# A change to a kernel

A Trainium2 kernel in Tile for eight cores. Each change is traced through the code before it is run; then its result is given, and at the end why.

## The inputs

From the reference program:

~~~python
D_MODEL = 1024
BATCH = 1
SEQ = 128
DEPTH = 2
DEC_BATCH = 1
DEC_SEQ = 256
PAST_LEN = 128
GRID_W = 64
N_EVEN = (DEPTH + 1) // 2
N_ODD = DEPTH // 2
CONV_DIM = 512
CONV_K = 3
POOL_WINDOWS = (2, 4, 8, 16)
N_POOL = 4
POOL_DIM = 512
POOL_GROUP = POOL_DIM // N_POOL
EVEN_IN = 3 * CONV_DIM + POOL_DIM
EVEN_MIX = CONV_DIM + POOL_DIM
N_HEADS = 8
QK_NOPE = 128
QK_ROPE = 64
QK_HEAD = QK_NOPE + QK_ROPE
V_DIM = 128
Q_RANK = 384
KV_RANK = 256
ROPE_THETA = 10000.0
Q_BLOCK = 128
FNET_GROUPS = 4
FNET_GROUP_DIM = 64
FNET_DIM = FNET_GROUPS * FNET_GROUP_DIM
ODD_IN = Q_RANK + KV_RANK + QK_ROPE + FNET_DIM
ODD_MIX = N_HEADS * V_DIM + FNET_DIM
D_FF = 2816
N_EXPERTS = 8
TOP_K = 2
D_FF_EXPERT = 1792
ALPHA = (2 * DEPTH) ** 0.25
BETA = (8 * DEPTH) ** -0.25
LN_EPS = 1e-5
RMS_EPS = 1e-6
kernel_name = "hybrid_diffusion_prefix_trunk_step"
~~~

The reference program's inputs, by name, type and shape, before any split over the cores:

~~~text
x_prompt: bfloat16 [1, 128, 1024]
x_sample: bfloat16 [1, 256, 1024]
cache_ckv: bfloat16 [1, 1, 128, 256]
cache_kpe: bfloat16 [1, 1, 128, 64]
c: bfloat16 [1, 1024]
c_ctx: bfloat16 [1024]
ada_w: bfloat16 [2, 1024, 6144]
ada_b: bfloat16 [2, 6144]
ln_g: bfloat16 [2, 2, 1024]
ln_b: bfloat16 [2, 2, 1024]
ev_w_in: bfloat16 [1, 1024, 2048]
ev_conv_w: bfloat16 [1, 3, 512]
ev_pool_w: bfloat16 [1, 4, 128, 128]
ev_pool_scale: bfloat16 [1, 512]
ev_w_out: bfloat16 [1, 1024, 1024]
ffn_w_gate: bfloat16 [1, 1024, 2816]
ffn_w_up: bfloat16 [1, 1024, 2816]
ffn_w_down: bfloat16 [1, 2816, 1024]
od_w_in: bfloat16 [1, 1024, 960]
od_q_norm: bfloat16 [1, 384]
od_kv_norm: bfloat16 [1, 256]
od_w_q_b: bfloat16 [1, 384, 1536]
od_w_kv_b: bfloat16 [1, 256, 2048]
od_fnet_w: bfloat16 [1, 256, 256]
od_w_out: bfloat16 [1, 1280, 1024]
moe_router: bfloat16 [1, 1024, 8]
moe_w_gate: bfloat16 [1, 8, 1024, 1792]
moe_w_up: bfloat16 [1, 8, 1024, 1792]
moe_w_down: bfloat16 [1, 8, 1792, 1024]
~~~

## The kernel

This version passes the check below. Parts that the changes do not touch are left out, as marked.

~~~python
import numpy as np
import ml_dtypes
from concourse import mybir
import concourse.bass as bass
BF = mybir.dt.bfloat16
H = mybir.dt.float16
F32 = mybir.dt.float32
I32 = mybir.dt.int32
AF = mybir.ActivationFunctionType
ALU = mybir.AluOpType
AX = mybir.AxisListType
GROUPS = [list(range(8))]
ALPHA = float(4 ** 0.25)
LN_EPS = 1e-5
RMS_EPS = 1e-6
LNEXP = "natural_log_exp_and_others"
SILU = "silu_and_others"
SYNC = mybir.DependencyInfo(mybir.DependencyClass.Sync, mybir.DependencyReason.DATA)
NOSYNC = mybir.DependencyInfo(mybir.DependencyClass.NoSync, mybir.DependencyReason.DATA)
SCALE = float(192 ** -0.5)
PAIR = ("core_a", "core_b")
ALL8 = ("core_a", "core_b", "hbm")
CAPS = (64, 96, 128, 160, 192)
NC = len(CAPS)
ARMS = [(a, b) for a in CAPS for b in CAPS] + [(384, 384)]
NP = 16
NS = 32
NT = 48
def input_shard_spec():
    return {
        "ada_w": (None, ALL8, None),
        "c": (None, ALL8),
        "c_ctx": (ALL8,),
        "ev_conv_w": (None, None, ALL8),
        "ffn_w_gate": (None, None, ALL8),
        "ffn_w_up": (None, None, ALL8),
        "ffn_w_down": (None, ALL8, None),
        "od_w_q_b": (None, None, ALL8),
        "od_w_kv_b": (None, None, ALL8),
        "moe_w_gate": (None, PAIR, None, "hbm"),
        "moe_w_up": (None, PAIR, None, "hbm"),
        "moe_w_down": (None, PAIR, "hbm", None),
    }
def _constants():
# ... lines 45 to 73 left out
    for r in range(8):
        w = (2, 4, 8, 16)[r // 2]
        def band(L):
            m = np.zeros((L, L))
            for q in range(L):
                lo, hi = max(q - w // 2, 0), min(q + w // 2, L)
                m[lo:hi, q] = 1.0 / (hi - lo)
                m[q, q] -= 1.0
            return m
# ... lines 83 to 85 left out
        same = seq[:, None] == seq[None, own]
        L = np.where(seq[None, own] == 1, 256.0, 128.0)
        th = 2 * np.pi * np.outer(pos, pos[own]) / L
        dc = np.where(same, np.cos(th) / np.sqrt(L), 0.0)
        ds = np.where(same, -np.sin(th) / np.sqrt(L), 0.0)
# ... lines 91 to 97 left out
def kernel(tc, ins, outs):
    nc = tc.nc
    common_np, per_np = _constants()
    common_d = nc.inline_tensor(common_np, name="k_common")
    per_d = nc.inline_tensor(per_np, name="k_per")
    with tc.sbuf_pool(name="w", bufs=1) as wp, tc.psum_pool(name="ps", bufs=7) as pp, tc.psum_pool(name="psw", bufs=1) as pw:
        _body(tc, nc, ins, outs, wp, pp, pw, common_d, per_d)
def _body(tc, nc, ins, outs, wp, pp, pw, common_d, per_d):
    stack = []
    def open_pool(name):
        cm = tc.sbuf_pool(name=name, bufs=1, reuse_waits="tile")
        stack.append((cm, cm.__enter__()))
    def close_pool():
        stack.pop()[0].__exit__(None, None, None)
    def T(shape, dt, name, tag=None):
        return stack[-1][1].tile(shape, dt, name=name, tag=tag or name)
    def W0(shape, name, tag=None):
        return T(shape, BF, name, tag)
    def W(shape, name, dt=BF):
        return wp.tile(shape, dt, name=name)
    def PS(name, dt=F32):
        return pp.tile([128, 512 if dt == F32 else 1024], dt, name="ps_" + name, tag="ps")
    mm = nc.tensor.matmul
    idle = wp.tile([128, 512], BF, name="idle")
    nc.gpsimd.memset(idle[:], 0.5)
    idle_ps = pw.tile([128, 512], F32, name="idle_ps")
    def keep_warm(n, after=None):
        for i in range(n):
            m = mm(idle_ps[:], lhsT=idle[:, 0:128], rhs=idle[:], start=True, stop=True)
            if i == 0 and after is not None:
                tc.add_manual_dep(m.ins, after.ins.name, SYNC, reason="warm")
    tt = nc.vector.tensor_tensor
    window = {"ev": None}
    def dma(out, in_):
        i = nc.sync.dma_start(out, in_)
        if window["ev"] is not None:
            tc.add_manual_dep(i.ins, window["ev"].ins.name, SYNC, reason="load window")
        return i
    def open_window(ev):
        window["ev"] = ev
    def bc(ap2, n):
        p, c = ap2.shape
        return ap2.unsqueeze(2).to_broadcast([p, c, n])
    def bm(ap2, n):
        p, t = ap2.shape
        return ap2.unsqueeze(1).to_broadcast([p, n, t])
    table = {"last": None, "users": [], "set": None}
    def use_table(name, after=None):
        if table["set"] == name:
            return
        load = nc.scalar.preload_act_table_set(name)
        if after is not None:
            tc.add_manual_dep(load.ins, after.ins.name, SYNC, reason="table order")
        if table["last"] is not None:
            tc.add_manual_dep(load.ins, table["last"].ins.name, NOSYNC, reason="table order")
        for u in table["users"]:
            tc.add_manual_dep(load.ins, u.ins.name, NOSYNC, reason="table order")
        table.update(last=load, users=[], set=name)
    def act_in_set(name, out, in_, func, **kw):
        use_table(name)
        i = nc.scalar.activation(out, in_, func, **kw)
        tc.add_manual_dep(i.ins, table["last"].ins.name, NOSYNC, reason="table order")
        table["users"].append(i)
        return i
# ... lines 162 to 165 left out
    def rsqrt(x, eps):
        if table_after[0] is not None:
            use_table(LNEXP, table_after[0][0])
        act_in_set(LNEXP, x, x, AF.Ln, bias=eps_t[:, eps : eps + 1])
        act_in_set(LNEXP, x, x, AF.Exp, scale=-0.5)
# ... lines 171 to 176 left out
    SEQS = ((0, 0, NP), (1, NP, NT))
    open_pool("layer0")
    pid = nc.sync.partition_id()
    cond_raw = T([128, 2], BF, "cond_raw")
    dma(cond_raw[:, 0:1], ins["c_ctx"].rearrange("(p o) -> p o", o=1))
    dma(cond_raw[:, 1:2], ins["c"].rearrange("o p -> p o"))
    ada = W0([128, 2, 6144], "ada")
    dma(ada[:, 0, 0:2048], ins["ada_w"][0, :, 0:2048])
    com = W([128, 8 * 128 + 384], "com")
    dma(com[:, 0:128], common_d[:, 0:128])
    vec = W0([128, 128], "vec")
    vec2 = W0([73, 128], "vec2")
    dma(vec[:96], ins["ada_b"].rearrange("l (b p) -> (l b) p", p=128))
    conv_t = W0([64, 3], "conv_t")
    dma(conv_t[:], ins["ev_conv_w"][0].rearrange("k c -> c k"))
    xall = W0([128, 3, 1024], "xall", "r1")
    dma(xall[:, 0, :], ins["x_prompt"][0])
    dma(xall[:, 1:3, :], ins["x_sample"][0].rearrange("(t p) d -> p t d", p=128))
    w_in = W0([128, 8, 256], "w_in")
    per = W([128, 640 + 8 * NT + NT + 16], "per")
    xown = W0([NT, 1024], "xown")
    pool_w = W0([128, 4, 128], "pool_w")
    ev_out = W0([128, 8, 1024], "ev_out")
    f_gate = W0([128, 8, 352], "f_gate")
    f_up = W0([128, 8, 352], "f_up")
    f_down = W0([128, 3, 1024], "f_down")
    od_in = W([128, 8, 1024], "od_in")
    fnw = W([128, 2, 256], "fnw")
# ... lines 205 to 214 left out
    def load_first():
        wi = ins["ev_w_in"][0].rearrange("(k p) f -> p k f", p=128)
        for slot, base in enumerate((0, 512, 1024, 1536)):
            dst = (128, 64, 0, 192)[slot]
            dma(w_in[:, :, dst : dst + 64], wi[:, :, bass.ds(pid * 64 + base, 64)])
        per_src = per_d[bass.ds(pid, 1)].rearrange("a p f -> (a p) f")
        dma(per[:, 0:640], per_src[:, 0:640])
        dma(com[:, 128:256], common_d[:, 128:256])
        dma(pool_w[:], ins["ev_pool_w"][0].rearrange("g (p f) d -> (g p) f d", f=4))
        dma(xown[:NP], ins["x_prompt"][0, bass.ds(pid * NP, NP), :])
        dma(xown[NP:], ins["x_sample"][0, bass.ds(pid * NS, NS), :])
        dma(vec2[0:32], ins["ln_g"].rearrange("l h (b p) -> (l h b) p", p=128))
        dma(vec2[32:64], ins["ln_b"].rearrange("l h (b p) -> (l h b) p", p=128))
        dma(vec2[64:68], ins["ev_pool_scale"].rearrange("o (b p) -> (o b) p", p=128))
        dma(vec2[68:71], ins["od_q_norm"].rearrange("o (b p) -> (o b) p", p=128))
        dma(vec2[71:73], ins["od_kv_norm"].rearrange("o (b p) -> (o b) p", p=128))
        dma(ada[:, 0, 2048:6144], ins["ada_w"][0, :, 2048:6144])
        dma(ev_out[:, 4:8, :], ins["ev_w_out"][0, 512:1024, :].rearrange("(f p) d -> p f d", p=128))
        dma(ev_out[:, 0:4, :], ins["ev_w_out"][0, 0:512, :].rearrange("(p f) d -> p f d", f=4))
    def load_ffn():
        dma(f_gate[:], ins["ffn_w_gate"][0].rearrange("(k p) f -> p k f", p=128))
        dma(f_up[:], ins["ffn_w_up"][0].rearrange("(k p) f -> p k f", p=128))
        dma(f_down[:, 0:2, :], ins["ffn_w_down"][0, 0:256, :].rearrange("(b p) d -> p b d", p=128))
        dma(f_down[:96, 2, :], ins["ffn_w_down"][0, 256:352, :])
    def load_odd():
        dma(od_in[:, :, 0:960], ins["od_w_in"][0].rearrange("(k p) f -> p k f", p=128))
        dma(com[:, 256:1408], common_d[:, 256:1408])
        dma(per[:, 640:], per_d[bass.ds(pid, 1)].rearrange("a p f -> (a p) f")[:, 640:])
        dma(fnw[:], ins["od_fnet_w"][0].rearrange("(b p) f -> p b f", p=128))
        dma(wq[:, :, 0:192], ins["od_w_q_b"][0].rearrange("(k p) f -> p k f", p=128))
        dma(wkv[:], ins["od_w_kv_b"][0].rearrange("(k p) f -> p k f", p=128))
        dma(cache[:, 0:256], ins["cache_ckv"][0, 0])
        dma(cache[:, 256:320], ins["cache_kpe"][0, 0])
        dma(cache[:, 320:384], ins["cache_kpe"][0, 0])
        dma(router[:], ins["moe_router"][0].rearrange("(k p) e -> p k e", p=128))
    def load_gate_up(h):
        for k in (slice(0, 4), slice(4, 8)):
            dma(m_gate[:, h, k, :], mg[:, h, k, :])
            dma(m_up[:, h, k, :], mu[:, h, k, :])
    ident = com[:, 0:128]
# ... lines 255 to 268 left out
    onehot = per[:, 640 + 9 * NT : 640 + 9 * NT + 16].rearrange("p (e x) -> p e x", e=2)
    def collective(out_ap, in_ap, repeat=None, rearrange=None, sizes=None):
        with tc.collective(replica_groups=GROUPS, shared_outs=[out_ap], sems=1) as cc:
            (recv,) = cc.sems
            inc = cc.remote_dma_broadcast_einops(
                out_ap, in_ap, remote_sem=recv, repeat=repeat, rearrange=rearrange, sizes=sizes
            )
            cc.wait_inc(recv, inc, acquire=[out_ap])
            return cc.last_trigger
    sig = T([128, 2], F32, "sig")
# ... lines 279 to 286 left out
    last_part = [None]
    last_mod = [None]
    def mod_part(tag, b0, b1):
        n = b1 - b0
        ps = PS("mod" + tag)
        for b in range(b0, b1):
            l, o = divmod(b, 48)
            mm(ps[:, (b - b0) * 2 : (b - b0) * 2 + 2], lhsT=ada[:, l, o * 128 : (o + 1) * 128], rhs=cond[:], start=True, stop=True)
        part = T([128, n * 2], F32, "mpart" + tag)
        last_part[0] = nc.vector.tensor_copy(part[:], ps[:, : n * 2])
        return part
    def mod_sum(got, b0, b1):
        red = modT[:, b0:b1, :].rearrange("p b c -> p (b c)")
        nc.vector.tensor_reduce(red, got[:].rearrange("p r f -> p f r"), axis=AX.X, op=ALU.add)
        tt(modT[:, b0:b1, :], modT[:, b0:b1, :], bc(bias_t[:, b0:b1], 2), op=ALU.add)
    def modulation(tag, b0, b1):
        part = mod_part(tag, b0, b1)
        got = T([128, 8, (b1 - b0) * 2], F32, "mgot" + tag)
        last_mod[0] = collective(got[:], part[:], repeat="R p f -> S p R f")
        mod_sum(got, b0, b1)
        return last_part[0]
# ... lines 308 to 310 left out
    keep_warm(3, last_part[0])
    def mod(l, j):
        return modT[:, l * 48 + j * 8 : l * 48 + j * 8 + 8, :]
    xT = T([128, 8, 384], H, "xT", "r2")
# ... lines 315 to 323 left out
    hT = T([128, 8, 384], H, "hT")
# ... lines 325 to 332 left out
    for k in range(8):
        mm(ps_a[:, :384], lhsT=w_in[:, k, 0:128], rhs=hT[:, k, :], start=(k == 0), stop=(k == 7))
    for k in range(8):
        mm(ps_b[:64, :384], lhsT=w_in[:, k, 128:192], rhs=hT[:, k, :], start=(k == 0), stop=(k == 7))
    for t in range(3):
        for k in range(8):
            mm(ps_u[:, t * 64 : (t + 1) * 64], lhsT=hT[:, k, t * 128 : (t + 1) * 128], rhs=w_in[:, k, 192:256], start=(k == 0), stop=(k == 7))
    gpad = T([64, 388], H, "gpad")
    nc.gpsimd.memset(gpad[:], 0.0)
    uc_s = T([64, 384], F32, "uc_s")
    ub_s = T([64, 384], F32, "ub_s")
    nc.scalar.copy(uc_s[:], ps_a[0:64, :384])
    nc.scalar.copy(ub_s[:], ps_a[64:128, :384])
    tt(gpad[:, 1:129], ps_b[:64, 0:128], uc_s[:, 0:128], op=ALU.mult)
    tt(gpad[:, 130:386], ps_b[:64, 128:384], uc_s[:, 128:384], op=ALU.mult)
# ... lines 348 to 355 left out
    yy = T([64, 8, 2, NT], H, "yy")
# ... lines 357 to 361 left out
    ps_p = PS("pool")
    mm(ps_p[:64, 0:128], lhsT=up[:, 0, :], rhs=band_p, start=True, stop=True)
    mm(ps_p[:64, 128:384], lhsT=up[:, 1, :], rhs=band_s[:, 0, :], start=True, stop=False)
    mm(ps_p[:64, 128:384], lhsT=up[:, 2, :], rhs=band_s[:, 1, :], start=False, stop=True)
    nc.scalar.copy(yp[:, :, 0:NP], ps_p[:64, 0:128].rearrange("p (r t) -> p r t", r=8))
    ev_yp = nc.scalar.copy(yp[:, :, NP:], ps_p[:64, 128:384].rearrange("p (r t) -> p r t", r=8))
    yy_all = T([128, 4, 2, NT], H, "yy_all")
    ya_all, yp_all = yy_all[:, :, 0, :], yy_all[:, :, 1, :]
    part_b = mod_part("b", 16, 48)
    got_b = T([128, 8, 64], F32, "mgotb")
    with tc.collective(replica_groups=GROUPS, shared_outs=[got_b[:], yy_all[:]], sems=2) as cc:
        inc = cc.remote_dma_broadcast_einops(got_b[:], part_b[:], remote_sem=cc.sems[0], repeat="R p f -> S p R f")
        cc.wait_inc(cc.sems[0], inc, acquire=[got_b[:]])
        inc = cc.remote_dma_broadcast_einops(
            yy_all[:].rearrange("p j c t -> p j (c t)"), yy[:].rearrange("p r c t -> p r (c t)"),
            remote_sem=cc.sems[1], rearrange="R (i j) S t -> S (R i) j t", sizes={"j": 4},
        )
        cc.wait_inc(cc.sems[1], inc, acquire=[yy_all[:]])
    mod_sum(got_b, 16, 48)
    open_window(cc.last_trigger)
    load_ffn()
    pv = PS("vec2", BF)
    nc.tensor.transpose(pv[:, 0:73], vec2[:, :], ident[:73, :73])
    vt = W([128, 73], "vt", F32)
    nc.vector.tensor_copy(vt[:], pv[:, 0:73])
    def lng(i):
        return vt[:, i * 8 : i * 8 + 8]
    def lnb(i):
        return vt[:, 32 + i * 8 : 32 + i * 8 + 8]
    po = PS("xo", BF)
    for k in range(8):
        nc.tensor.transpose(po[:, k * NT : (k + 1) * NT], xown[:, k * 128 : (k + 1) * 128], ident[:NT, :NT])
    xa0 = T([128, 8, NT], F32, "xa0")
    nc.scalar.mul(xa0[:].rearrange("p k t -> p (k t)"), po[:, : 8 * NT], ALPHA)
    pool_after = [None]
    def affine(i, l, j_shift, j_scale):
        G = W([128, 8, 2], "G%d" % i, F32)
        B = W([128, 8, 2], "B%d" % i, F32)
        g0 = nc.gpsimd.tensor_scalar(G[:], mod(l, j_scale), 1.0, None, op0=ALU.add)
        if pool_after[0] is not None:
            tc.add_manual_dep(g0.ins, pool_after[0].ins.name, NOSYNC, reason="order")
        nc.gpsimd.tensor_tensor(B[:], G[:], bc(lnb(i), 2), op=ALU.mult)
        nc.gpsimd.tensor_tensor(B[:], B[:], mod(l, j_shift), op=ALU.add)
        nc.gpsimd.tensor_tensor(G[:], G[:], bc(lng(i), 2), op=ALU.mult)
        return G, B
    GB = [affine(0, 0, 3, 4)]
    va = W([128, 64], "va", F32)
    nc.gpsimd.tensor_scalar(va[:], vt[:, 0:64], ALPHA, None, op0=ALU.mult)
    last_ln = [None]
    last_st = [None]
    def layernorm(i, y_quarter, xa, gate, send=None, last=False):
        z = T([128, 8, NT], F32, "z%d" % i, "z")
        zb = T([128, 8, 2, NT], BF, "zb%d" % i, "zb")
        ps = PS("ln%d" % i)
        for j in range(4):
            ks = slice(2 * j, 2 * j + 2)
            y3 = y_quarter(j).rearrange("p (k t) -> p k t", k=2)
            for s, a, b in SEQS:
                tt(z[:, ks, a:b], y3[:, :, a:b], bc(gate[:, ks, s], b - a), op=ALU.mult)
            tt(z[:, ks], z[:, ks], xa[:, ks], op=ALU.add)
            nc.scalar.copy(zb[:, ks, 0], z[:, ks])
            tt(zb[:, ks, 1], z[:, ks], z[:, ks], op=ALU.mult)
            for k in (2 * j, 2 * j + 1):
                mm(ps[:, 0 : 2 * NT], lhsT=ones_d, rhs=zb[:, k].rearrange("p q t -> p (q t)"), start=(k == 0), stop=(k == 7))
        mean, e2 = ps[:, 0:NT], ps[:, NT : 2 * NT]
        st = T([128, 2, NT], F32, "st%d" % i, "st")
        m2, var = st[:, 0, :], st[:, 1, :]
        nc.vector.tensor_copy(m2, mean)
        nc.vector.scalar_tensor_tensor(var, mean, -1.0, m2, op0=ALU.mult, op1=ALU.mult)
        tt(var, var, e2, op=ALU.add)
        last_st[0] = nc.vector.tensor_scalar(var, var, 0.0, None, op0=ALU.max)
        rsqrt(var, 0)
        t = T([128, 8, NT], F32, "t%d" % i, "t")
        c0 = tt(z[:], z[:], bm(m2, 8), op=ALU.subtract)
        tc.add_manual_dep(c0.ins, last_st[0].ins.name, NOSYNC, reason="order")
        if last:
            tt(t[:], z[:], bc(lng(i), NT), op=ALU.mult)
            h = T([128, 8, NT], BF, "o%d" % i)
        else:
            G, B = GB[i]
            for s, a, b in SEQS:
                tt(t[:, :, a:b], z[:, :, a:b], bc(G[:, :, s], b - a), op=ALU.mult)
            h = W([128, 8, NT], "h%d" % i, H)
        for half in range(2):
            ks = slice(4 * half, 4 * half + 4)
            tt(t[:, ks], t[:, ks], bm(var, 4), op=ALU.mult)
            if last:
                last_ln[0] = tt(h[:, ks], t[:, ks], bc(lnb(i)[:, ks], NT), op=ALU.add)
            else:
                for s, a, b in SEQS:
                    last_ln[0] = tt(h[:, ks, a:b], t[:, ks, a:b], bc(B[:, ks, s], b - a), op=ALU.add)
            if send is not None:
                send(half, h)
        if last:
            return h, None
        xn = W([128, 8, NT], "xn%d" % i, F32)
        r0 = tt(z[:], z[:], bm(var, 8), op=ALU.mult)
        tc.add_manual_dep(r0.ins, last_ln[0].ins.name, NOSYNC, reason="order")
        tt(z[:], z[:], bc(va[:, i * 8 : i * 8 + 8], NT), op=ALU.mult)
        tt(xn[:], z[:], bc(va[:, 32 + i * 8 : 40 + i * 8], NT), op=ALU.add)
        return h, xn
    ps_y = [PS("yb%d" % g) for g in range(4)]
    for g in range(4):
        for f in range(4):
            r = slice(32 * g, 32 * g + 32)
            mm(ps_y[g][:, :NT], lhsT=pool_w[r, f, :], rhs=yp_all[r, f, :], start=(f == 0), stop=(f == 3), tile_position=(32 * g, 0))
    yb = T([128, 4, NT], H, "yb")
    for g in range(4):
        nc.vector.tensor_scalar(yb[:, g, :], ps_y[g][:, :NT], vt[:, 64 + g : 65 + g], None, op0=ALU.mult)
    ps0 = PS("y0")
    def y0_quarter(j):
        for d in (2 * j, 2 * j + 1):
            for k in range(8):
                rhs = yb[:, k - 4, :] if k >= 4 else ya_all[:, k, :]
                mm(ps0[:, d * NT : (d + 1) * NT], lhsT=ev_out[:, k, d * 128 : (d + 1) * 128], rhs=rhs, start=(k == 0), stop=(k == 7))
        return ps0[:, 2 * j * NT : (2 * j + 2) * NT]
    h1_t = T([128, 2, 8, 4, NT], H, "h1_all", "r1")
    h1_all = [h1_t[:, half] for half in range(2)]
    def gather_halves(cc, dst):
        def send(half, h):
            inc = cc.remote_dma_broadcast_einops(
                dst[half].rearrange("p r k t -> p r (k t)"),
                h[:, 4 * half : 4 * half + 4, :].rearrange("p k t -> p (k t)"),
                remote_sem=cc.sems[half], repeat="R p f -> S p R f",
            )
            cc.wait_inc(cc.sems[half], inc, acquire=[dst[half]])
        return send
    with tc.collective(replica_groups=GROUPS, shared_outs=h1_all, sems=2) as cc:
        h1, xa1 = layernorm(0, y0_quarter, xa0, mod(0, 2), gather_halves(cc, h1_all))
    act = T([128, 3, 384], H, "act")
    open_window(cc.last_trigger)
    dma(ada[:, 1, :], ins["ada_w"][1])
    keep_warm(10, last_st[0])
    sl = T([128, 3, 384], F32, "sl", "r2")
    for b, n in ((0, 128), (1, 128), (2, 96)):
        pg, pu = PS("fg%d" % b), PS("fu%d" % b)
        for half in range(2):
            for ps, w in ((pg, f_gate), (pu, f_up)):
                for k in range(4 * half, 4 * half + 4):
                    mm(ps[:n, :384], lhsT=w[:, k, b * 128 : b * 128 + n], rhs=h1_all[half][:, :, k % 4, :], start=(k == 0), stop=(k == 7))
        if b == 1:
            modulation("c", 48, 96)
            open_window(last_mod[0])
            load_odd()
        ev_sl = act_in_set(SILU, sl[:n, b, :], pg[:n, :384], AF.Silu)
        tt(act[:n, b, :], sl[:n, b, :], pu[:n, :384], op=ALU.mult)
    def reduce_parts(tag, produce):
        part = [T([128, 8, 2, NT], H, "part%s%d" % (tag, j))[:] for j in range(4)]
        got_t = T([128, 4, 8, 2 * NT], H, "got" + tag, "hT")
        got = [got_t[:, j] for j in range(4)]
        for d in range(8):
            view, ps_view = produce(d, part[d // 2][:, :, d % 2, :])
            last_part[0] = (nc.scalar.copy if d % 2 else nc.vector.tensor_copy)(view, ps_view)
        return exchange_parts(tag, part, got)
    def exchange_parts(tag, part, got):
        with tc.collective(replica_groups=GROUPS, shared_outs=got, sems=4) as cc:
            for j in range(4):
                inc = cc.remote_dma_broadcast_einops(
                    got[j], part[j].rearrange("p s k t -> p s (k t)"), remote_sem=cc.sems[j], rearrange="R p S f -> S p R f"
                )
                cc.wait_inc(cc.sems[j], inc, acquire=[got[j]])
        last_trig[0] = cc.last_trigger
        y_ps = PS("sum" + tag)
        def quarter(j):
            for r in range(8):
                last_sum[0] = mm(y_ps[:, j * 2 * NT : (j + 1) * 2 * NT], lhsT=ident, rhs=got[j][:, r, :], start=(r == 0), stop=(r == 7))
            return y_ps[:, j * 2 * NT : (j + 1) * 2 * NT]
        return quarter
    last_sum = [None]
    last_trig = [None]
    def ffn_down(d, dst):
        ps = PS("fd%d" % d)
        for b, n in ((0, 128), (1, 128), (2, 96)):
            mm(ps[:, :384], lhsT=f_down[:n, b, d * 128 : (d + 1) * 128], rhs=act[:n, b, :], start=(b == 0), stop=(b == 2))
        return dst, ps[:, :384].rearrange("p (r t) -> p r t", r=8)
    y1 = reduce_parts("f", ffn_down)
    pool_after[0] = last_trig[0]
    GB += [affine(1, 1, 0, 1), affine(2, 1, 3, 4)]
    h2, xa2 = layernorm(1, y1, xa1, mod(0, 5))
    close_pool()
    open_pool("layer1")
    od_out = W0([128, 10, 1024], "od_out")
    m_down = W0([128, 2, 7, 1024], "m_down")
    md = ins["moe_w_down"][0].rearrange("e (k p) f -> p e k f", p=128)
    odo = ins["od_w_out"][0].rearrange("(k p) f -> p k f", p=128)
    open_window(last_trig[0])
    load_gate_up(0)
    keep_warm(6, last_st[0])
    open_pool("attn")
    def rot_cols(dst, src):
        for o in (0, 32):
            nc.gpsimd.tensor_scalar(dst[:, :, o : o + 16], src[:, :, o + 16 : o + 32], -1.0, None, op0=ALU.mult)
            nc.gpsimd.tensor_copy(dst[:, :, o + 16 : o + 32], src[:, :, o : o + 16])
    rot_cols(wq[:, :, 192:256], wq[:, :, 128:192])
    rot_cols(od_in[:, :, 960:1024], od_in[:, :, 640:704])
    wcs = W([128, 2, 2, 256], "wcs")
    for b in range(2):
        ps = PS("wcs%d" % b)
        mm(ps[:, 0:256], lhsT=bdc, rhs=fnw[:, b, :], start=True, stop=True)
        mm(ps[:, 256:512], lhsT=bds, rhs=fnw[:, b, :], start=True, stop=True)
        nc.scalar.copy(wcs[:, b].rearrange("p c f -> p (c f)"), ps[:, :])
    kT = T([128, 512], H, "kT")
    kpe = T([128, 512], H, "kpe")
    vv = T([128, 4, 128], H, "vv")
    pc = PS("cacheT", BF)
    for b in range(3):
        nc.tensor.transpose(pc[:, b * 128 : (b + 1) * 128], cache[:, b * 128 : (b + 1) * 128], ident)
    cckvT = T([128, 2, 128], H, "cckvT")
    nc.vector.tensor_copy(cckvT[:].rearrange("p b t -> p (b t)"), pc[:, 0:256])
    nc.vector.tensor_copy(kpe[:, 128:256], pc[:, 256:384])
    pk = PS("cachek")
    for b in range(2):
        mm(pk[:, 0:128], lhsT=wkv[:, b, 0:128], rhs=cckvT[:, b, :], start=(b == 0), stop=(b == 1))
    for b in range(2):
        mm(pk[:, 128:256], lhsT=cckvT[:, b, :], rhs=wkv[:, b, 128:256], start=(b == 0), stop=(b == 1))
    nc.scalar.copy(kT[:, 128:256], pk[:, 0:128])
    nc.vector.tensor_copy(vv[:, 1, :], pk[:, 128:256])
    ps_i = PS("odin")
    cols = [(0, 128), (128, 256), (256, 384), (384, 512), (512, 640), None, (704, 832), (832, 960)]
    for b, cc_ in enumerate(cols):
        for k in range(8):
            o = ps_i[:, b * NT : (b + 1) * NT]
# ... lines 584 to 590 left out
    pi = ps_i[:, : 8 * NT].rearrange("p (b t) -> p b t", b=8)
# ... lines 592 to 608 left out
    ss = T([128, 4, NT], F32, "ss")
# ... lines 610 to 618 left out
    act_in_set(LNEXP, ss[:, 2:4, :], ss[:, 2:4, :], AF.Exp, scale=-0.5)
    lat = T([128, 8, NT], H, "lat")
    L = [T([128, 8, 4, NT], H, "L%d" % half) for half in range(2)]
    with tc.collective(replica_groups=GROUPS, shared_outs=[l[:] for l in L], sems=2) as cc:
        send = gather_halves(cc, [l[:] for l in L])
        for b in range(4):
            nc.vector.scalar_tensor_tensor(lat[:, b, :], pi[:, b, :], vt[:, 68 + b : 69 + b], ss[:, 0 if b < 3 else 1, :], op0=ALU.mult, op1=ALU.mult)
        send(0, lat)
        nc.vector.scalar_tensor_tensor(lat[:, 4, :], pi[:, 4, :], vt[:, 72:73], ss[:, 1, :], op0=ALU.mult, op1=ALU.mult)
        nc.vector.tensor_copy(lat[:, 5, :], ps_d[:, 0:NT])
        tt(fm[:, 0], pi[:, 6:8, :], fm[:, 0], op=ALU.subtract)
        tt(lat[:, 6:8, :], fm[:, 0], ss[:, 2:4, :], op=ALU.mult)
        send(1, lat)
    trig = cc.last_trigger
    def seqs(t, b):
        return L[b // 4][:, :, b % 4, 0:NP], L[b // 4][:, :, b % 4, NP:NT]
    def Lb(b):
        return L[b // 4][:, :, b % 4, :]
    open_window(trig)
    keep_warm(12, ev_ss)
    for q in range(2):
        dma(od_out[:, 5 * q : 5 * q + 5, :], odo[:, 5 * q : 5 * q + 5, :])
# ... lines 641 to 647 left out
    qT = T([128, 2, 384], H, "qT")
    def unperm(dst, src_ps, eng):
        s3 = src_ps.rearrange("p (r t) -> p r t", r=8)
        eng(dst[0].rearrange("p (r t) -> p r t", r=8), s3[:, :, 0:NP])
        eng(dst[1].rearrange("p (r t) -> p r t", r=8), s3[:, :, NP:NT])
# ... lines 653 to 676 left out
    tiles = ((0, 0, 128), (128, 128, 384), (256, 128, 384))
    order = (1, 2, 0)
# ... lines 679 to 681 left out
        ps = ps_sc[qt] = PS("s%d" % qt)
# ... lines 683 to 692 left out
    for qt in order:
# ... lines 694 to 701 left out
        PT = T([128, 384], H, "PT%d" % qt)
# ... lines 703 to 707 left out
    at = T([128, 8, NT], H, "at")
# ... lines 709 to 711 left out
    G = T([96, 4, 512], H, "fG")
# ... lines 713 to 716 left out
        ps = PS("fg_%d" % j)
# ... lines 718 to 737 left out
    ps2 = PS("y2")
    def y2_quarter(j):
        for d in (2 * j, 2 * j + 1):
            for n, k in enumerate((8, 9, 0, 1, 2, 3, 4, 5, 6, 7)):
                rhs = ft[:, k - 8, :] if k >= 8 else at[:, k, :]
                mm(ps2[:, d * NT : (d + 1) * NT], lhsT=od_out[:, k, d * 128 : (d + 1) * 128], rhs=rhs, start=(n == 0), stop=(n == 9))
        return ps2[:, 2 * j * NT : (2 * j + 2) * NT]
    h3, xa3 = layernorm(2, y2_quarter, xa2, mod(1, 2))
    close_pool()
    open_pool("moe")
    ps_r = PS("router")
    for k in range(8):
        mm(ps_r[:NT, 0:8], lhsT=h3[:, k, :], rhs=router[:, k, :], start=(k == 0), stop=(k == 7))
    row = T([NT, 1024], BF, "row")
    gts = T([NT, 8], H, "gts")
    lg = T([NT, 8], F32, "lg")
    nc.vector.tensor_copy(lg[:], ps_r[:NT, 0:8])
    top = T([NT, 8], F32, "top")
    nc.vector.max(out=top[:], in_=lg[:])
    dlt = T([NT, 8], F32, "dlt")
    nc.vector.tensor_scalar(dlt[:], lg[:], top[:, 0:1], None, op0=ALU.subtract)
    ex = T([NT, 8], F32, "ex")
    act_in_set(LNEXP, ex[:], dlt[:], AF.Exp)
    msk = T([NT, 8], F32, "msk")
    nc.vector.tensor_scalar(msk[:], lg[:], top[:, 1:2], None, op0=ALU.is_ge)
    tt(ex[:], ex[:], msk[:], op=ALU.mult)
    den = T([NT, 1], F32, "den")
    nc.vector.tensor_reduce(den[:], ex[:], axis=AX.X, op=ALU.add)
    nc.vector.reciprocal(den[:], den[:])
    nc.vector.tensor_scalar(gts[:], ex[:], den[:, 0:1], None, op0=ALU.mult)
    pr = [PS("rows%d" % q, H) for q in range(2)]
    for k in range(8):
        nc.tensor.transpose(pr[k // 4][:NT, k % 4 * 128 : (k % 4 + 1) * 128], h3[:, k, :], identH[:])
    ev_row = nc.scalar.copy(row[:, 0:512], pr[0][:NT, 0:512])
    nc.vector.tensor_copy(row[:, 512:1024], pr[1][:NT, 0:512])
    rows = T([128, 3, 1024], BF, "rows")
    gates = T([128, 3, 8], H, "gates")
    with tc.collective(replica_groups=GROUPS, shared_outs=[rows[:], gates[:]], sems=2) as cc:
        for i, (dst, src) in enumerate(((gates, gts), (rows, row))):
            inc = cc.remote_dma_broadcast_einops(
                dst[:], src[:], remote_sem=cc.sems[i], repeat="R (i j) f -> S (R i) j f", sizes={"j": 3}
            )
            cc.wait_inc(cc.sems[i], inc, acquire=[dst[:]])
    open_window(cc.last_trigger)
    for e in range(2):
# ... lines 783 to 818 left out
    S = [T([128, 3, 384], H, "S%d" % e) for e in range(2)]
# ... lines 820 to 823 left out
    for e in range(2):
        for t in range(3):
            nc.vector.tensor_scalar(Sg[e][:, t, :], S[e][:, t, :], gate[:, t, e : e + 1], None, op0=ALU.mult)
    parts = [T([128, 8, 2, NT], H, "partm%d" % j)[:] for j in range(4)]
    hE = [T([128, 8, 384], H, "hE%d" % e) for e in range(2)]
    actE = [T([128, 7, 384], BF, "actE%d" % e) for e in range(2)]
    slE = T([128, 2, 384], H, "slE")
    Y = T([128, 6, 1024], BF, "Y")
    SgT = T([128, 6, 384], H, "SgT")
    def expert_pair(number, caps):
        tiles = []
# ... lines 835 to 869 left out
    got_t = T([128, 4, 8, 2 * NT], H, "gotm", "hE0")
# ... lines 871 to 878 left out
    with tc.collective(replica_groups=GROUPS, shared_outs=[f[:] for f in fin_all], sems=2) as cc:
        def send_final(half, o):
            cols = slice(512 * half, 512 * half + 512)
            pf = PS("fin%d" % half, BF)
            for k in range(4):
                nc.tensor.transpose(pf[:NT, k * 128 : (k + 1) * 128], o[:, 4 * half + k, :], ident)
            (nc.scalar.copy if half == 0 else nc.vector.tensor_copy)(fin[:, cols], pf[:NT, 0:512])
            inc = cc.remote_dma_broadcast_einops(fin_all[half][:], fin[:, cols], remote_sem=cc.sems[half], repeat="R p f -> S p R f")
            cc.wait_inc(cc.sems[half], inc, acquire=[fin_all[half][:]])
        layernorm(3, lambda j: y_m[j], xa3, mod(1, 5), send_final, last=True)
    for half in range(2):
        cols = slice(512 * half, 512 * half + 512)
# ... lines 891 to 895 left out
~~~

## The check

Each version is built for the chip and then run in the instruction-level simulator with its race detector on. The run must end, and the outputs must be finite and agree with the reference within bounds. A version can fail by a data race, a semaphore race, a deadlock, NaN or inf, wrong values, a read of memory that it has not written, or a refusal by the build. The simulator fills memory that was never written with NaN and refuses most reads of bytes that still belong to an earlier tile. Tile gives a tile its slot at its first write; tiles of one tag take their slots in the order in which the code first writes them, while other ready work may be reordered; a deadlock over slots is found when the kernel is built. The race detector takes semaphore waits and drains, with what follows from them, as order. Queue order serves between TensorE's matmuls and transposes, except in the row-tile case below; on another engine it does not order a compute instruction's write after an earlier compute instruction's read, whatever the distance. It also counts as data races, when nothing orders them, two engines on one PSUM bank and 32-partition quadrant, reads included; two matmuls from different row tiles of one tiling mode into one bank and quadrant; and two Pool instructions in which different Q7 cores both read or both write the same 16 partitions, the cores being counted from each operand's start partition. A wait on an engine's compute instruction covers its earlier compute instructions. Most reads of SBUF or PSUM bytes last written under another tensor's name are refused, padding included.

## Change 1, to the kernel above

~~~diff
--- before.py
+++ after.py
@@ -28,6 +28,7 @@
 NT = 48
 def input_shard_spec():
     return {
+        "ev_pool_scale": (None, PAIR),
         "ada_w": (None, ALL8, None),
         "c": (None, ALL8),
         "c_ctx": (ALL8,),
@@ -185,7 +186,7 @@
     com = W([128, 8 * 128 + 384], "com")
     dma(com[:, 0:128], common_d[:, 0:128])
     vec = W0([128, 128], "vec")
-    vec2 = W0([73, 128], "vec2")
+    vec2 = W0([69, 128], "vec2")
     dma(vec[:96], ins["ada_b"].rearrange("l (b p) -> (l b) p", p=128))
     conv_t = W0([64, 3], "conv_t")
     dma(conv_t[:], ins["ev_conv_w"][0].rearrange("k c -> c k"))
@@ -195,8 +196,10 @@
     w_in = W0([128, 8, 256], "w_in")
     per = W([128, 640 + 8 * NT + NT + 16], "per")
     xown = W0([NT, 1024], "xown")
-    pool_w = W0([128, 4, 128], "pool_w")
-    ev_out = W0([128, 8, 1024], "ev_out")
+    pool_w = W0([64, 128], "pool_w")
+    pool_s = W0([128, 1], "pool_s")
+    ev_a = W0([64, 1024], "ev_a")
+    ev_b = W0([128, 1024], "ev_b")
     f_gate = W0([128, 8, 352], "f_gate")
     f_up = W0([128, 8, 352], "f_up")
     f_down = W0([128, 3, 1024], "f_down")
@@ -220,22 +223,23 @@
         per_src = per_d[bass.ds(pid, 1)].rearrange("a p f -> (a p) f")
         dma(per[:, 0:640], per_src[:, 0:640])
         dma(com[:, 128:256], common_d[:, 128:256])
-        dma(pool_w[:], ins["ev_pool_w"][0].rearrange("g (p f) d -> (g p) f d", f=4))
+        dma(pool_w[:], ins["ev_pool_w"][0].rearrange("g p d -> (g p) d")[bass.ds(pid * 64, 64), :])
+        dma(pool_s[:], ins["ev_pool_scale"].rearrange("o p -> p o"))
+        dma(ev_a[:], ins["ev_w_out"][0, bass.ds(pid * 64, 64), :])
+        dma(ev_b[:], ins["ev_w_out"][0, bass.ds((pid // 2) * 128 + 512, 128), :])
         dma(xown[:NP], ins["x_prompt"][0, bass.ds(pid * NP, NP), :])
         dma(xown[NP:], ins["x_sample"][0, bass.ds(pid * NS, NS), :])
         dma(vec2[0:32], ins["ln_g"].rearrange("l h (b p) -> (l h b) p", p=128))
         dma(vec2[32:64], ins["ln_b"].rearrange("l h (b p) -> (l h b) p", p=128))
-        dma(vec2[64:68], ins["ev_pool_scale"].rearrange("o (b p) -> (o b) p", p=128))
-        dma(vec2[68:71], ins["od_q_norm"].rearrange("o (b p) -> (o b) p", p=128))
-        dma(vec2[71:73], ins["od_kv_norm"].rearrange("o (b p) -> (o b) p", p=128))
+        dma(vec2[64:67], ins["od_q_norm"].rearrange("o (b p) -> (o b) p", p=128))
+        dma(vec2[67:69], ins["od_kv_norm"].rearrange("o (b p) -> (o b) p", p=128))
         dma(ada[:, 0, 2048:6144], ins["ada_w"][0, :, 2048:6144])
-        dma(ev_out[:, 4:8, :], ins["ev_w_out"][0, 512:1024, :].rearrange("(f p) d -> p f d", p=128))
-        dma(ev_out[:, 0:4, :], ins["ev_w_out"][0, 0:512, :].rearrange("(p f) d -> p f d", f=4))
-    def load_ffn():
         dma(f_gate[:], ins["ffn_w_gate"][0].rearrange("(k p) f -> p k f", p=128))
         dma(f_up[:], ins["ffn_w_up"][0].rearrange("(k p) f -> p k f", p=128))
+    def load_ffn():
         dma(f_down[:, 0:2, :], ins["ffn_w_down"][0, 0:256, :].rearrange("(b p) d -> p b d", p=128))
         dma(f_down[:96, 2, :], ins["ffn_w_down"][0, 256:352, :])
+        dma(ada[:, 1, :], ins["ada_w"][1])
     def load_odd():
         dma(od_in[:, :, 0:960], ins["od_w_in"][0].rearrange("(k p) f -> p k f", p=128))
         dma(com[:, 256:1408], common_d[:, 256:1408])
@@ -337,6 +341,30 @@
     for t in range(3):
         for k in range(8):
             mm(ps_u[:, t * 64 : (t + 1) * 64], lhsT=hT[:, k, t * 128 : (t + 1) * 128], rhs=w_in[:, k, 192:256], start=(k == 0), stop=(k == 7))
+    def reduce_parts(tag, produce):
+        part = [T([128, 8, 2, NT], H, "part%s%d" % (tag, j), "part%d" % j)[:] for j in range(4)]
+        got_t = T([128, 4, 8, 2 * NT], H, "got" + tag, "hT")
+        got = [got_t[:, j] for j in range(4)]
+        for d in range(8):
+            view, ps_view = produce(d, part[d // 2][:, :, d % 2, :])
+            last_part[0] = (nc.scalar.copy if d % 2 else nc.vector.tensor_copy)(view, ps_view)
+        return exchange_parts(tag, part, got)
+    def exchange_parts(tag, part, got):
+        with tc.collective(replica_groups=GROUPS, shared_outs=got, sems=4) as cc:
+            for j in range(4):
+                inc = cc.remote_dma_broadcast_einops(
+                    got[j], part[j].rearrange("p s k t -> p s (k t)"), remote_sem=cc.sems[j], rearrange="R p S f -> S p R f"
+                )
+                cc.wait_inc(cc.sems[j], inc, acquire=[got[j]])
+        last_trig[0] = cc.last_trigger
+        def quarter(j):
+            y_ps = PS("sum%s%d" % (tag, j))
+            for r in range(8):
+                last_sum[0] = mm(y_ps[:, 0 : 2 * NT], lhsT=ident, rhs=got[j][:, r, :], start=(r == 0), stop=(r == 7))
+            return y_ps[:, 0 : 2 * NT]
+        return quarter
+    last_sum = [None]
+    last_trig = [None]
     gpad = T([64, 388], H, "gpad")
     nc.gpsimd.memset(gpad[:], 0.0)
     uc_s = T([64, 384], F32, "uc_s")
@@ -365,25 +393,28 @@
     mm(ps_p[:64, 128:384], lhsT=up[:, 2, :], rhs=band_s[:, 1, :], start=False, stop=True)
     nc.scalar.copy(yp[:, :, 0:NP], ps_p[:64, 0:128].rearrange("p (r t) -> p r t", r=8))
     ev_yp = nc.scalar.copy(yp[:, :, NP:], ps_p[:64, 128:384].rearrange("p (r t) -> p r t", r=8))
-    yy_all = T([128, 4, 2, NT], H, "yy_all")
-    ya_all, yp_all = yy_all[:, :, 0, :], yy_all[:, :, 1, :]
-    part_b = mod_part("b", 16, 48)
-    got_b = T([128, 8, 64], F32, "mgotb")
-    with tc.collective(replica_groups=GROUPS, shared_outs=[got_b[:], yy_all[:]], sems=2) as cc:
-        inc = cc.remote_dma_broadcast_einops(got_b[:], part_b[:], remote_sem=cc.sems[0], repeat="R p f -> S p R f")
-        cc.wait_inc(cc.sems[0], inc, acquire=[got_b[:]])
-        inc = cc.remote_dma_broadcast_einops(
-            yy_all[:].rearrange("p j c t -> p j (c t)"), yy[:].rearrange("p r c t -> p r (c t)"),
-            remote_sem=cc.sems[1], rearrange="R (i j) S t -> S (R i) j t", sizes={"j": 4},
-        )
-        cc.wait_inc(cc.sems[1], inc, acquire=[yy_all[:]])
-    mod_sum(got_b, 16, 48)
-    open_window(cc.last_trigger)
+    modulation("b", 16, 48)
+    yaf = yy[:, :, 0, :]
+    ypf = yy[:, :, 1, :]
+    pool_f = T([128, 1], F32, "pool_f")
+    nc.gpsimd.tensor_copy(pool_f[:], pool_s[:])
+    ps_y = PS("yb")
+    mm(ps_y[:, :384], lhsT=pool_w[:], rhs=ypf, start=True, stop=True)
+    yb = T([128, 384], H, "yb")
+    nc.vector.tensor_scalar(yb[:], ps_y[:, :384], pool_f[:, 0:1], None, op0=ALU.mult)
+    def even_out(d, dst):
+        ps = PS("eo%d" % d)
+        cols = slice(d * 128, (d + 1) * 128)
+        mm(ps[:, :384], lhsT=ev_a[:, cols], rhs=yaf, start=True, stop=False)
+        mm(ps[:, :384], lhsT=ev_b[:, cols], rhs=yb[:], start=False, stop=True)
+        return dst, ps[:, :384].rearrange("p (r t) -> p r t", r=8)
+    y0 = reduce_parts("e", even_out)
+    open_window(last_trig[0])
     load_ffn()
     pv = PS("vec2", BF)
-    nc.tensor.transpose(pv[:, 0:73], vec2[:, :], ident[:73, :73])
-    vt = W([128, 73], "vt", F32)
-    nc.vector.tensor_copy(vt[:], pv[:, 0:73])
+    nc.tensor.transpose(pv[:, 0:69], vec2[:, :], ident[:69, :69])
+    vt = W([128, 69], "vt", F32)
+    nc.vector.tensor_copy(vt[:], pv[:, 0:69])
     def lng(i):
         return vt[:, i * 8 : i * 8 + 8]
     def lnb(i):
@@ -409,8 +440,11 @@
     nc.gpsimd.tensor_scalar(va[:], vt[:, 0:64], ALPHA, None, op0=ALU.mult)
     last_ln = [None]
     last_st = [None]
+    z = W([128, 8, NT], "z", F32)
+    st = W([128, 2, NT], "st", F32)
+    xn = W([128, 8, NT], "xn", F32)
+    hW = W([128, 8, NT], "hW", H)
     def layernorm(i, y_quarter, xa, gate, send=None, last=False):
-        z = T([128, 8, NT], F32, "z%d" % i, "z")
         zb = T([128, 8, 2, NT], BF, "zb%d" % i, "zb")
         ps = PS("ln%d" % i)
         for j in range(4):
@@ -424,7 +458,6 @@
             for k in (2 * j, 2 * j + 1):
                 mm(ps[:, 0 : 2 * NT], lhsT=ones_d, rhs=zb[:, k].rearrange("p q t -> p (q t)"), start=(k == 0), stop=(k == 7))
         mean, e2 = ps[:, 0:NT], ps[:, NT : 2 * NT]
-        st = T([128, 2, NT], F32, "st%d" % i, "st")
         m2, var = st[:, 0, :], st[:, 1, :]
         nc.vector.tensor_copy(m2, mean)
         nc.vector.scalar_tensor_tensor(var, mean, -1.0, m2, op0=ALU.mult, op1=ALU.mult)
@@ -441,7 +474,7 @@
             G, B = GB[i]
             for s, a, b in SEQS:
                 tt(t[:, :, a:b], z[:, :, a:b], bc(G[:, :, s], b - a), op=ALU.mult)
-            h = W([128, 8, NT], "h%d" % i, H)
+            h = hW
         for half in range(2):
             ks = slice(4 * half, 4 * half + 4)
             tt(t[:, ks], t[:, ks], bm(var, 4), op=ALU.mult)
@@ -454,27 +487,12 @@
                 send(half, h)
         if last:
             return h, None
-        xn = W([128, 8, NT], "xn%d" % i, F32)
-        r0 = tt(z[:], z[:], bm(var, 8), op=ALU.mult)
-        tc.add_manual_dep(r0.ins, last_ln[0].ins.name, NOSYNC, reason="order")
-        tt(z[:], z[:], bc(va[:, i * 8 : i * 8 + 8], NT), op=ALU.mult)
-        tt(xn[:], z[:], bc(va[:, 32 + i * 8 : 40 + i * 8], NT), op=ALU.add)
-        return h, xn
-    ps_y = [PS("yb%d" % g) for g in range(4)]
-    for g in range(4):
-        for f in range(4):
-            r = slice(32 * g, 32 * g + 32)
-            mm(ps_y[g][:, :NT], lhsT=pool_w[r, f, :], rhs=yp_all[r, f, :], start=(f == 0), stop=(f == 3), tile_position=(32 * g, 0))
-    yb = T([128, 4, NT], H, "yb")
-    for g in range(4):
-        nc.vector.tensor_scalar(yb[:, g, :], ps_y[g][:, :NT], vt[:, 64 + g : 65 + g], None, op0=ALU.mult)
-    ps0 = PS("y0")
-    def y0_quarter(j):
-        for d in (2 * j, 2 * j + 1):
-            for k in range(8):
-                rhs = yb[:, k - 4, :] if k >= 4 else ya_all[:, k, :]
-                mm(ps0[:, d * NT : (d + 1) * NT], lhsT=ev_out[:, k, d * 128 : (d + 1) * 128], rhs=rhs, start=(k == 0), stop=(k == 7))
-        return ps0[:, 2 * j * NT : (2 * j + 2) * NT]
+        def residual():
+            tt(xn[:], z[:], bm(var, 8), op=ALU.mult)
+            tt(xn[:], xn[:], bc(va[:, i * 8 : i * 8 + 8], NT), op=ALU.mult)
+            tt(xn[:], xn[:], bc(va[:, 32 + i * 8 : 40 + i * 8], NT), op=ALU.add)
+            return xn
+        return h, residual
     h1_t = T([128, 2, 8, 4, NT], H, "h1_all", "r1")
     h1_all = [h1_t[:, half] for half in range(2)]
     def gather_halves(cc, dst):
@@ -487,11 +505,12 @@
             cc.wait_inc(cc.sems[half], inc, acquire=[dst[half]])
         return send
     with tc.collective(replica_groups=GROUPS, shared_outs=h1_all, sems=2) as cc:
-        h1, xa1 = layernorm(0, y0_quarter, xa0, mod(0, 2), gather_halves(cc, h1_all))
+        h1, res1 = layernorm(0, y0, xa0, mod(0, 2), gather_halves(cc, h1_all))
     act = T([128, 3, 384], H, "act")
-    open_window(cc.last_trigger)
-    dma(ada[:, 1, :], ins["ada_w"][1])
-    keep_warm(10, last_st[0])
+    modulation("c", 48, 96)
+    open_window(last_mod[0])
+    load_odd()
+    keep_warm(9, last_st[0])
     sl = T([128, 3, 384], F32, "sl", "r2")
     for b, n in ((0, 128), (1, 128), (2, 96)):
         pg, pu = PS("fg%d" % b), PS("fu%d" % b)
@@ -499,55 +518,17 @@
             for ps, w in ((pg, f_gate), (pu, f_up)):
                 for k in range(4 * half, 4 * half + 4):
                     mm(ps[:n, :384], lhsT=w[:, k, b * 128 : b * 128 + n], rhs=h1_all[half][:, :, k % 4, :], start=(k == 0), stop=(k == 7))
-        if b == 1:
-            modulation("c", 48, 96)
-            open_window(last_mod[0])
-            load_odd()
         ev_sl = act_in_set(SILU, sl[:n, b, :], pg[:n, :384], AF.Silu)
         tt(act[:n, b, :], sl[:n, b, :], pu[:n, :384], op=ALU.mult)
-    def reduce_parts(tag, produce):
-        part = [T([128, 8, 2, NT], H, "part%s%d" % (tag, j))[:] for j in range(4)]
-        got_t = T([128, 4, 8, 2 * NT], H, "got" + tag, "hT")
-        got = [got_t[:, j] for j in range(4)]
-        for d in range(8):
-            view, ps_view = produce(d, part[d // 2][:, :, d % 2, :])
-            last_part[0] = (nc.scalar.copy if d % 2 else nc.vector.tensor_copy)(view, ps_view)
-        return exchange_parts(tag, part, got)
-    def exchange_parts(tag, part, got):
-        with tc.collective(replica_groups=GROUPS, shared_outs=got, sems=4) as cc:
-            for j in range(4):
-                inc = cc.remote_dma_broadcast_einops(
-                    got[j], part[j].rearrange("p s k t -> p s (k t)"), remote_sem=cc.sems[j], rearrange="R p S f -> S p R f"
-                )
-                cc.wait_inc(cc.sems[j], inc, acquire=[got[j]])
-        last_trig[0] = cc.last_trigger
-        y_ps = PS("sum" + tag)
-        def quarter(j):
-            for r in range(8):
-                last_sum[0] = mm(y_ps[:, j * 2 * NT : (j + 1) * 2 * NT], lhsT=ident, rhs=got[j][:, r, :], start=(r == 0), stop=(r == 7))
-            return y_ps[:, j * 2 * NT : (j + 1) * 2 * NT]
-        return quarter
-    last_sum = [None]
-    last_trig = [None]
     def ffn_down(d, dst):
         ps = PS("fd%d" % d)
         for b, n in ((0, 128), (1, 128), (2, 96)):
             mm(ps[:, :384], lhsT=f_down[:n, b, d * 128 : (d + 1) * 128], rhs=act[:n, b, :], start=(b == 0), stop=(b == 2))
         return dst, ps[:, :384].rearrange("p (r t) -> p r t", r=8)
+    xa1 = res1()
     y1 = reduce_parts("f", ffn_down)
     pool_after[0] = last_trig[0]
     GB += [affine(1, 1, 0, 1), affine(2, 1, 3, 4)]
-    h2, xa2 = layernorm(1, y1, xa1, mod(0, 5))
-    close_pool()
-    open_pool("layer1")
-    od_out = W0([128, 10, 1024], "od_out")
-    m_down = W0([128, 2, 7, 1024], "m_down")
-    md = ins["moe_w_down"][0].rearrange("e (k p) f -> p e k f", p=128)
-    odo = ins["od_w_out"][0].rearrange("(k p) f -> p k f", p=128)
-    open_window(last_trig[0])
-    load_gate_up(0)
-    keep_warm(6, last_st[0])
-    open_pool("attn")
     def rot_cols(dst, src):
         for o in (0, 32):
             nc.gpsimd.tensor_scalar(dst[:, :, o : o + 16], src[:, :, o + 16 : o + 32], -1.0, None, op0=ALU.mult)
@@ -560,13 +541,13 @@
         mm(ps[:, 0:256], lhsT=bdc, rhs=fnw[:, b, :], start=True, stop=True)
         mm(ps[:, 256:512], lhsT=bds, rhs=fnw[:, b, :], start=True, stop=True)
         nc.scalar.copy(wcs[:, b].rearrange("p c f -> p (c f)"), ps[:, :])
-    kT = T([128, 512], H, "kT")
-    kpe = T([128, 512], H, "kpe")
-    vv = T([128, 4, 128], H, "vv")
+    kT = W([128, 512], "kT", H)
+    kpe = W([128, 512], "kpe", H)
+    vv = W([128, 4, 128], "vv", H)
     pc = PS("cacheT", BF)
     for b in range(3):
         nc.tensor.transpose(pc[:, b * 128 : (b + 1) * 128], cache[:, b * 128 : (b + 1) * 128], ident)
-    cckvT = T([128, 2, 128], H, "cckvT")
+    cckvT = W([128, 2, 128], "cckvT", H)
     nc.vector.tensor_copy(cckvT[:].rearrange("p b t -> p (b t)"), pc[:, 0:256])
     nc.vector.tensor_copy(kpe[:, 128:256], pc[:, 256:384])
     pk = PS("cachek")
@@ -576,6 +557,17 @@
         mm(pk[:, 128:256], lhsT=cckvT[:, b, :], rhs=wkv[:, b, 128:256], start=(b == 0), stop=(b == 1))
     nc.scalar.copy(kT[:, 128:256], pk[:, 0:128])
     nc.vector.tensor_copy(vv[:, 1, :], pk[:, 128:256])
+    h2, res2 = layernorm(1, y1, xa1, mod(0, 5))
+    close_pool()
+    open_pool("layer1")
+    od_out = W0([128, 10, 1024], "od_out")
+    m_down = W0([128, 2, 7, 1024], "m_down")
+    md = ins["moe_w_down"][0].rearrange("e (k p) f -> p e k f", p=128)
+    odo = ins["od_w_out"][0].rearrange("(k p) f -> p k f", p=128)
+    open_window(last_trig[0])
+    load_gate_up(0)
+    keep_warm(6, last_st[0])
+    open_pool("attn")
     ps_i = PS("odin")
     cols = [(0, 128), (128, 256), (256, 384), (384, 512), (512, 640), None, (704, 832), (832, 960)]
     for b, cc_ in enumerate(cols):
@@ -622,14 +614,15 @@
     with tc.collective(replica_groups=GROUPS, shared_outs=[l[:] for l in L], sems=2) as cc:
         send = gather_halves(cc, [l[:] for l in L])
         for b in range(4):
-            nc.vector.scalar_tensor_tensor(lat[:, b, :], pi[:, b, :], vt[:, 68 + b : 69 + b], ss[:, 0 if b < 3 else 1, :], op0=ALU.mult, op1=ALU.mult)
+            nc.vector.scalar_tensor_tensor(lat[:, b, :], pi[:, b, :], vt[:, 64 + b : 65 + b], ss[:, 0 if b < 3 else 1, :], op0=ALU.mult, op1=ALU.mult)
         send(0, lat)
-        nc.vector.scalar_tensor_tensor(lat[:, 4, :], pi[:, 4, :], vt[:, 72:73], ss[:, 1, :], op0=ALU.mult, op1=ALU.mult)
+        nc.vector.scalar_tensor_tensor(lat[:, 4, :], pi[:, 4, :], vt[:, 68:69], ss[:, 1, :], op0=ALU.mult, op1=ALU.mult)
         nc.vector.tensor_copy(lat[:, 5, :], ps_d[:, 0:NT])
         tt(fm[:, 0], pi[:, 6:8, :], fm[:, 0], op=ALU.subtract)
         tt(lat[:, 6:8, :], fm[:, 0], ss[:, 2:4, :], op=ALU.mult)
         send(1, lat)
     trig = cc.last_trigger
+    xa2 = res2()
     def seqs(t, b):
         return L[b // 4][:, :, b % 4, 0:NP], L[b // 4][:, :, b % 4, NP:NT]
     def Lb(b):
@@ -742,7 +735,7 @@
                 rhs = ft[:, k - 8, :] if k >= 8 else at[:, k, :]
                 mm(ps2[:, d * NT : (d + 1) * NT], lhsT=od_out[:, k, d * 128 : (d + 1) * 128], rhs=rhs, start=(n == 0), stop=(n == 9))
         return ps2[:, 2 * j * NT : (2 * j + 2) * NT]
-    h3, xa3 = layernorm(2, y2_quarter, xa2, mod(1, 2))
+    h3, res3 = layernorm(2, y2_quarter, xa2, mod(1, 2))
     close_pool()
     open_pool("moe")
     ps_r = PS("router")
@@ -758,11 +751,8 @@
     nc.vector.tensor_scalar(dlt[:], lg[:], top[:, 0:1], None, op0=ALU.subtract)
     ex = T([NT, 8], F32, "ex")
     act_in_set(LNEXP, ex[:], dlt[:], AF.Exp)
-    msk = T([NT, 8], F32, "msk")
-    nc.vector.tensor_scalar(msk[:], lg[:], top[:, 1:2], None, op0=ALU.is_ge)
-    tt(ex[:], ex[:], msk[:], op=ALU.mult)
     den = T([NT, 1], F32, "den")
-    nc.vector.tensor_reduce(den[:], ex[:], axis=AX.X, op=ALU.add)
+    nc.vector.scalar_tensor_tensor(ex[:], lg[:], top[:, 1:2], ex[:], op0=ALU.is_ge, op1=ALU.mult, accum_out=den[:])
     nc.vector.reciprocal(den[:], den[:])
     nc.vector.tensor_scalar(gts[:], ex[:], den[:, 0:1], None, op0=ALU.mult)
     pr = [PS("rows%d" % q, H) for q in range(2)]
@@ -824,7 +814,9 @@
     for e in range(2):
         for t in range(3):
             nc.vector.tensor_scalar(Sg[e][:, t, :], S[e][:, t, :], gate[:, t, e : e + 1], None, op0=ALU.mult)
-    parts = [T([128, 8, 2, NT], H, "partm%d" % j)[:] for j in range(4)]
+    xa3 = res3()
+    parts_t = T([128, 4, 8, 2, NT], H, "partm")
+    parts = [parts_t[:, j] for j in range(4)]
     hE = [T([128, 8, 384], H, "hE%d" % e) for e in range(2)]
     actE = [T([128, 7, 384], BF, "actE%d" % e) for e in range(2)]
     slE = T([128, 2, 384], H, "slE")
~~~

### Trace

1. Hunks in order.
   - Shard spec gains `ev_pool_scale` over PAIR.
   - `vec2` shrinks to 69 rows. `pool_w` becomes [64,128]; `pool_s`, `ev_a` and `ev_b` replace `ev_out`.
   - `load_first`: new slices, `vec2` rows 64 to 68, `f_gate`/`f_up` moved in. `load_ffn` takes `ada[:, 1, :]`.
   - `reduce_parts`/`exchange_parts` move up; part tags become `part0..3`, and each quarter gets its own PSUM tile.
   - The `yy_all` exchange is replaced by local matmuls, then `reduce_parts("e", ...)`.
   - `vt` has 69 columns.
   - `z`, `st`, `xn`, `hW` move to the permanent pool; the residual becomes a deferred call.
   - Old `ps_y`/`y0_quarter` removed.
   - `modulation("c")`, `load_odd` and `res1` are reordered; the cache and `wcs` work precedes layernorm 1, with `kT`, `kpe`, `vv`, `cckvT` permanent.
   - `vt` indices shift; `res2` and `res3` are placed later.
   - The router uses `accum_out`; `parts` become views of `parts_t`.

2. Does the scale shard match the pool group? The scale has 512 values over four PAIR shards, 128 each. Core r uses window `(2, 4, 8, 16)[r // 2]`, and `ev_b` uses `(pid // 2) * 128 + 512`. The expert weights already shard eight experts over PAIR, two per pair. With ALL8 as (core_a, core_b, hbm), index pid gives pair index pid // 2. For pid 0, 3, 7: groups 0, 1, 3. `pool_s` is [128,1] on both sides.

3. Is the even mixing still the same sum? Pool input columns are `pid * 64 + 1536`, so core 3 owns channels 192 to 255: group 1, upper half. `pool_w` takes rows 192 to 255 of the flattened (g p), the same channels. The matmul has K=64 and output [128,384]: half of group 1's contraction. Scaling by `pool_f` is linear, and `ev_b` takes rows 640 to 767, group 1's outputs. Cores 2 and 3 each add a half. `ev_a` rows 192 to 255 match the convolution slice `pid * 64`. Summing eight cores gives the whole product.

4. Token layout: `yy` is [64,8,2,48], and `yaf` and `ypf` are [64,8,48] with step 96. Eight times 48 is 384, the output's columns. `even_out` views them as (r t) and writes `part[:, :, d % 2, :]`, shape [128,8,48]. Slice S goes to core S, whose quarter j gets 96 columns, (k t) with k=2. That is what `y_quarter(j)` is split into. d=0 lands in part 0 slot 0, d=3 in part 1 slot 1, d=7 in part 3 slot 1.

5. Are new names written before being read? `vec2` rows: 0 to 31, 32 to 63, 64 to 66 (384/128 = 3), 67 to 68 (256/128 = 2), in all 69. `vt[:, 64 + b]` for b=0..2 is the q norm, b=3 is column 67, the first kv column; 68 is the second. `pool_f` is written on Pool, SBUF to SBUF, before `nc.vector.tensor_scalar` reads it. `ada[:, 1, :]` is requested in `load_ffn`, before `modulation("c", 48, 96)` uses `divmod(b, 48)` with l=1.

6. Do the PSUM slots suffice? Seven slots share tag `ps`. `yb` is first written, then eo0..eo6 run; eo6 needs `yb`'s slot, already drained by the scale into SBUF. In layernorm 0, sum e0 is written, read by Vector, then ln0 opens and stays; e1, e2, e3 are each released after their reads. For the last layer `y_m` is defined out of sight; even with four sums live, ln3 and two `fin` tiles make seven. Before layernorm 1, wcs0, wcs1, cacheT and cachek drain on their own inputs, none of which comes from layernorm 1. Nothing closes a loop. Separate quarter banks also keep TensorE's next sum off the bank that Vector reads.

7. Does reuse of `hT` and part tags clash? `hT` holds 8*384*2 = 6144 bytes; `gote` holds 4*8*96*2 = 6144. The slot's earlier readers are the `w_in` matmuls, traced before. `gotf` follows the `gote` reads in layernorm 0. The collective declares `shared_outs=got`, the same route by which `gotf` took this slot previously. partf0 follows parte0, whose reader is the broadcast traced in `exchange_parts`, so the slot's release depends on that accessor.

8. Can the permanent `z`, `st`, `xn`, `hW` be overwritten early? `res1()` stands before `layernorm(1, ...)`, `res2()` before layernorm 2, `res3()` before layernorm 3. Each reads `z` after the mean subtraction and `var` in `st`, both still that layer's. `xn` is rewritten by `res2` only after layernorm 1 read it as `xa1`; likewise `res3` after `xa2`. Tile records these write-after-read dependencies. `hW` is broadcast as h1, read as h2 by `odin`, then rewritten as h3; every reader is traced before the next writer, and the broadcast's source is an access of that tile. The formula changes only by writing into `xn` instead of `z`.

9. What goes with the removed residual order edge? The data dependency on `c0`'s write of `z` remains. The four-row-tile matmuls, with their `tile_position`, vanish and take no wait anyone else needs. The `yy_all` collective's wait vanishes together with every printed reader of `yy_all`.

10. Space. Permanent: removed three `h` (2304) and three `xn` (4608), 6912 bytes; added 1536+384+1536+768 = 4224, plus 1024*3+512 = 3584, in all 7808. Growth is 896 bytes. Layer 0 loses 16384 of `ev_out` and gains 4096; attn loses the 3584. Growth is small; the full total cannot be formed from the print.

11. Router: `scalar_tensor_tensor(ex, lg, top[:, 1:2], ex, is_ge, mult, accum_out=den[:])`. Elementwise it gives (lg >= second) times ex, the same masked value; output and in1 coincide exactly, and all operands are fp32 starting at partition 0. Does the accumulator add? If it multiplied, six masked zeros would give den 0 and an infinite reciprocal. The Trainium skill calls it a fused accumulator for scalar-tensor work plus reduce but does not state this op's fold; a sum is the ordinary meaning and nothing printed contradicts it. This stays the open risk.

12. Modulation c before the FFN: `load_odd` opens on `last_mod[0]`, and `wq`, `od_in`, `cache`, `wkv` are requested there, ahead of `rot_cols` and the cache matmuls. `kT`, `kpe`, `vv` are now permanent under the same names, so their later readers find the same tiles. Layer 0 closes after layernorm 1, and `res2` touches only permanent tiles.

13. `parts_t[:, j]` has shape [128,8,2,48], as each earlier view had, 6144 bytes in total. Its writers sit in the partly hidden `expert_pair`; the shape they see is unchanged.

14. Weighing: no certain fault was found. The riskiest new access is the rewrite of `hW` and `z` across layers, closed by each `resN()` and send standing in the trace before the next writer. The accumulator fold and the `pid // 2` expression are the residual doubts. The forecast is a pass.

Verdict before the run: it passes the check (chance of passing: 75 in 100).

### Result

The version passed the check.

## Why change 1 passed

A near version deadlocked:

~~~text
concourse.bass_interp.DeadlockException: Deadlock detected!
Tile partm_1456 (needed by I-1875, InstTensorCopy from kernel.py::857) is waiting for a slot of tag 'hE1' of pool 'moe' (bufs=1); all of that tag's slots are held by hE1_1458.
Tile ps_sc0_7_1900 (needed by I-1901, InstMatmult from kernel.py::855) is waiting for a slot of tag 'ps' of pool 'ps' (bufs=7); all of that tag's slots are held by ps_sc0_0_1872, ps_sc0_1_1876, ps_sc0_2_1880, ps_sc0_3_1884, ps_sc0_4_1888, ps_sc0_5_1892, ps_sc0_6_1896.
If the tiles on a line above must be live at the same time, raise bufs= for their tag or give some of them another tag.
[cut]
~~~

From that version to this one:

~~~diff
--- before.py
+++ after.py
@@ -443,4 +443,6 @@
     z = W([128, 8, NT], "z", F32)
     st = W([128, 2, NT], "st", F32)
+    xn = W([128, 8, NT], "xn", F32)
+    hW = W([128, 8, NT], "hW", H)
     def layernorm(i, y_quarter, xa, gate, send=None, last=False):
         zb = T([128, 8, 2, NT], BF, "zb%d" % i, "zb")
@@ -473,5 +475,5 @@
             for s, a, b in SEQS:
                 tt(t[:, :, a:b], z[:, :, a:b], bc(G[:, :, s], b - a), op=ALU.mult)
-            h = W([128, 8, NT], "h%d" % i, H)
+            h = hW
         for half in range(2):
             ks = slice(4 * half, 4 * half + 4)
@@ -486,5 +488,4 @@
         if last:
             return h, None
-        xn = W([128, 8, NT], "xn%d" % i, F32)
         def residual():
             tt(xn[:], z[:], bm(var, 8), op=ALU.mult)
@@ -815,5 +816,5 @@
             nc.vector.tensor_scalar(Sg[e][:, t, :], S[e][:, t, :], gate[:, t, e : e + 1], None, op0=ALU.mult)
     xa3 = res3()
-    parts_t = T([128, 4, 8, 2, NT], H, "partm", "hE1")
+    parts_t = T([128, 4, 8, 2, NT], H, "partm")
     parts = [parts_t[:, j] for j in range(4)]
     hE = [T([128, 8, 384], H, "hE%d" % e) for e in range(2)]
~~~

The place where this version could most easily have broken is the slot for `parts_t`. Tile gives a slot at the first write, and a tile holds it until all its accessors are done, so two tiles that must be live together cannot share a tag with `bufs=1`. The page on Tile supplies the release rule and the message supplies the conflict.

The near version wrote `parts_t = T([128, 4, 8, 2, NT], H, "partm", "hE1")`. Its build stopped because `partm_1456`, needed by I-1875, an InstTensorCopy, waited for the only `hE1` slot, held by `hE1_1458`. All seven `ps` slots were held by `ps_sc0_0_1872` to `ps_sc0_6_1896`, so `ps_sc0_7_1900` could not start either. Likely the blocked copies drain those PSUM tiles, and accesses that come later in the code still hold `hE1`. Those lines of `expert_pair` are not printed.

This version drops the fourth argument. `T` then falls back to `tag or name`, so `partm` gets its own slot of 6144 bytes and no longer waits for `hE1`. The kernel before the change had the same protection: four tiles `partm0` to `partm3`, each its own tag. The remaining sharing, `got_t` on tag `hE0`, comes after `expert_pair` in the code.

The trace in hindsight. Step 13 looked at the right tile but compared only shapes and bytes. It never asked which slot `parts_t` takes or who holds it, so the default tag was not named as the closing fact. Step 6 tested PSUM slots only.

One number is false. Step 10: "Growth is 896 bytes". Step 1 also says that `xn` and `hW` move to the permanent pool; the earlier `xn%d` and `h%d` were already made there by `W`, and of the four only `z` and `st` move.

Steps 6 and 13 rested in part on left-out lines of `expert_pair` and `y_m`. Step 11 took the sum as the accumulator's fold on ordinary meaning; the passing run settles that for the simulator, as it does the `pid // 2` slice of step 14, and nothing about the chip.

To carry over. When several tiles are merged into one, or given a tag, in a pool with `bufs=1`, check which other tile holds that tag's slot at the first write and whether it still has readers to come.
